# A change to a kernel

A Trainium2 kernel in raw Bass. Each change is traced through the code before it is run; then its result is given, and at the end why.

## The inputs

From the reference program:

~~~python
D_MODEL = 1024
BATCH = 1
SEQ = 1024
DEPTH = 1
MIX_WIDTH = D_MODEL
ATT_WIDTH = MIX_WIDTH // 2
POOL_WIDTH = MIX_WIDTH - ATT_WIDTH
HEAD_DIM = 64
N_Q_HEADS = ATT_WIDTH // HEAD_DIM
N_KV_HEADS = 2
Q_PER_KV = N_Q_HEADS // N_KV_HEADS
KV_WIDTH = N_KV_HEADS * HEAD_DIM
Q_BLOCK = 128
GRID_W = 64
AXIS_ROPE_DIM = HEAD_DIM // 2
ROPE_THETA = 10000.0
POOL_WINDOWS = (2, 4, 8, 16)
N_POOL_GROUPS = len(POOL_WINDOWS)
POOL_GROUP_DIM = POOL_WIDTH // N_POOL_GROUPS
IN_PROJ_WIDTH = ATT_WIDTH + 2 * KV_WIDTH + POOL_WIDTH
D_FF = 2816
CONV_W = 3
N_MOD = 6
EPS = 1e-6
CTX_LEN = 256
W_CONV = 512
W_FNO = 512
N_FGROUPS = 4
N_HEADS = 8
W_ATTN = N_HEADS * HEAD_DIM
WIN_H = 8
WIN_W = 16
Q_BLOCK_W = 16
K_BLOCK_W = 2 * WIN_W
N_BRANCH = 3
NEG_INF = -1e30
D_IN = 4 * W_CONV + 2 * W_FNO + 4 * W_ATTN + N_BRANCH * D_MODEL
KV_LO = 4 * W_CONV + 2 * W_FNO + W_ATTN
KV_HI = KV_LO + 2 * W_ATTN
_drawn_inputs = setup_inputs
def setup_inputs(seed=0):
    out = dict(first_inputs(seed))
    for name, value in second_inputs(seed + 1).items():
        if name != "x":
            out[name + "_2"] = value
    return out
def setup_inputs(seed=0):
    import zlib
    import numpy as np
    out = dict(_drawn_inputs(seed))
    spreads = {}
    factors = {'b_ada': 5.099,
     'norm1_g': 8.0,
     'q_norm_g': 8.0,
     'k_norm_g': 8.0,
     'pool_scale': 2.876,
     'norm2_g': 8.0,
     'conv_b': 8.0,
     'ctx_2': 6.136,
     'c_ctx_2': 2.859,
     'norm_g_2': 3.98,
     'b_ada_2': 8.0,
     'b_in_2': 8.0,
     'b_conv_2': 64.0,
     'rpb_2': 200.0}
    for name, (base, spread) in spreads.items():
        noise = np.random.default_rng([zlib.crc32(name.encode()), seed]).standard_normal(out[name].shape)
        drawn = base * np.exp(spread * noise) if base else spread * noise
        out[name] = __import__('jax').numpy.asarray(drawn.astype(out[name].dtype))
    for name, factor in factors.items():
        out[name] = (out[name] * factor).astype(out[name].dtype)
    return out
~~~

## The kernel

This version passes the check below. Parts that the changes do not touch are left out, as marked.

~~~python
import math
from contextlib import ExitStack, contextmanager
import numpy as np
import concourse.bass as bass
from concourse import mybir
F32 = mybir.dt.float32
F32R = mybir.dt.float32r
ACT = mybir.ActivationFunctionType
ALU = mybir.AluOpType
AX = mybir.AxisListType
P = 128
D = 1024
T = 1024
KD = D // P
TT = T // P
HALF = 512
QT = 256
HD = 64
# ... lines 19 to 22 left out
POOL_W = (2, 4, 8, 16)
# ... lines 24 to 28 left out
NB = GRID // QW
# ... lines 30 to 39 left out
HALVES = (slice(0, HALF), slice(HALF, T))
def norm_step(q, h):
    return 1 if q == 0 else 2 * q + h
# ... lines 43 to 49 left out
IN_ORDER = ("k", "p0", "q0", "p1", "m0", "q1", "p2", "m1", "q2", "p3", "m2", "q3", "m3", "v")
MIX_AT = [IN_ORDER.index(f"m{g}") for g in range(4)]
POOL_AT = [IN_ORDER.index(f"p{g}") for g in range(4)]
TURN_AT = [IN_ORDER.index(name) for name in ("k", "q0", "q1", "q2", "q3")]
# ... lines 54 to 59 stand in the diff
_n = N_OUT1 + KD
for _g in GROUPS:
    N_UP.append(_n)
    N_DOWN.append(_n + 2 * _g)
# ... lines 64 to 71 left out
_VECS = [("b_ada", 48), ("norm1_g", 8), ("pool_scale", 4), ("norm2_g", 8), ("conv_w", 132), ("conv_b", 44),
         ("b_ada_2", 24), ("norm_g_2", 8), ("b_in_2", 64), ("w_conv_2", 12), ("b_conv_2", 4), ("final_g_2", 8),
# ... lines 74 to 78 left out
_CONSTS = [("ident", 128), ("headmean", 128), ("rot", 128), ("headsel", 2), ("one", 1), ("eps", 1), ("zero", 1), ("edge", 64)]
# ... lines 80 to 85 left out
        self.eng, self.sem, self.done, self.before = eng, sem, 0, 0
# ... lines 87 to 98 left out
        self.before, self.done = 0, first + count * each
def build(nc, A, out):
    ctx = ExitStack()
    with ctx:
# ... lines 103 to 105 left out
        def sem(name):
            return ctx.enter_context(nc.semaphore(name))
# ... lines 108 to 119 left out
        EX = [at(f"EX{s}", kb, [P, T]) for s, kb in enumerate((64, 68, 16, 20))]
# ... lines 121 to 130 left out
        ADA2 = [at(f"ADA2{s}", kb, [P, 2, D]) for s, kb in enumerate((8, 152))]
# ... lines 132 to 147 left out
        BIAS = [at(f"BIAS{half}", 4.5 * half, [P, 3, NLOC]) for half in range(2)]
# ... lines 149 to 151 left out
        EX2 = [at(f"EX2{s}", kb, [P, NKEY]) for s, kb in enumerate((112, 114.5, 29.5, 135))]
# ... lines 153 to 171 left out
        S = at("S", 0, [P, KD, T])
        SL = at("SL", 0, [P, KD, T], F32R)
        SH = at("SH", 96, [P, KD, T], F32R)
        XT2 = at("XT2", 32, [P, KD, T])
# ... lines 176 to 179 left out
        C2D = [at(f"C2D{v}", 152 + 4 * v, [P, D]) for v in range(2)]
        ADA4 = [at(f"ADA4{s}", 32 + 16 * s, [P, 4, D]) for s in range(2)]
        WH = [at(f"WH{s}", 168 + 4 * s, [P, KD, P], F32R) for s in range(2)]
        WL = [at(f"WL{s}", 176 + 4 * s, [P, KD, P], F32R) for s in range(2)]
# ... lines 184 to 189 stand in the diff
        CON = at("CON", 200 + 1.5625, [P, NCONST])
        small = 200 + 1.5625 + 1.8125
        MOD1 = at("MOD1", small, [P, 48])
        MOD2 = at("MOD2", small + 0.1875, [P, 24, 2])
# ... lines 194 to 197 left out
        RS = at("RS", small + 0.625, [P, TT])
# ... lines 199 to 205 left out
        SUM = at("SUM", small + 1.46875, [P, 8])
# ... lines 207 to 209 left out
        def vec(name, j=0, w=1):
            c = VCOL[name] + j
            return VEC[:, c:c + w] if isinstance(j, int) else VEC[:, bass.ds(c, w)]
        def con(name, w, j=0):
            return CON[:, CCOL[name] + j:CCOL[name] + j + w]
        ident, one, eps, zero = con("ident", P), con("one", 1), con("eps", 1), con("zero", 1)
        acc = ctx.enter_context(nc.psum_tensor("acc", [P, 2, T], F32))
        turn = ctx.enter_context(nc.psum_tensor("turn", [P, T], F32))
        bank6 = ctx.enter_context(nc.psum_tensor("bank6", [P, HALF], F32))
        bank7 = ctx.enter_context(nc.psum_tensor("bank7", [P, HALF], F32))
        turns = [turn[:, 0:HALF], turn[:, HALF:], bank7[:, :]]
# ... lines 221 to 231 left out
        sd_ready, rs_ready, rb_done = sem("sd_ready"), sem("rs_ready"), sem("rb_done")
# ... lines 233 to 260 left out
            sem("pv2_done"), sem("o2_ready"))
        cbh_ready, cbl_ready = sem("cbh_ready"), sem("cbl_ready")
        dft_in, fold_ready, chan_done, vw_ready, seq_done, sb_ready, y_ready, brh_ready = (
            sem("dft_in"), sem("fold_ready"), sem("chan_done"), sem("vw_ready"), sem("seq_done"), sem("sb_ready"),
# ... lines 265 to 270 stand in the diff
            return slice(k, k + 1) if isinstance(k, int) else bass.ds(k, 1)
        def column(x, c):
            x = x[:, :, :].rearrange("p t h -> p (t h)")
            return x[:, c:c + 1] if isinstance(c, int) else x[:, bass.ds(c, 1)]
        block = ctx.enter_context(nc.Block())
        @block.sync
        def _(sp):
            def load_w(n, slot, name, index, k, first=False):
                if not first:
                    sp.wait_ge(w_split, n - 1)
                sp.dma_start(WF[slot][:, 0:k, :], A[name][index, :, :].rearrange("p (k n) -> p k n", n=P)
                             if isinstance(index, int) else
                             A[name][bass.ds(index, 1), :, :].rearrange("a p (k n) -> (a p) k n", n=P)
# ... lines 284 to 344 left out
            for g, gk in enumerate(GROUPS):
                for s in range(2):
                    load_w(N_UP[g] + s, s, "w8", w8 + s, KD)
                if g == 0:
                    sp.wait_ge(acc_done, N_OUT1 + KD)
                    for v, c in enumerate((C1D, *C2D)):
# ... lines 351 to 382 left out
            def load_bias(it, i):
                head, half = i // 2, i % 2
# ... lines 385 to 388 left out
                sp.dma_start(BIAS[half][:, :, :], src[:, 3 * half:3 * half + 3, :]).then_inc(bias_in[half], 16)
# ... lines 390 to 422 left out
                load_w(N_OUT2 + s, s, "w8", w8 + s, KD)
            sp.wait_ge(acc_done, N_OUT2 - 1)
            sp.dma_start(XT2[:, :, :], out.rearrange("k p t -> p k t")).then_inc(x_back, 16)
            with sp.Fori(1, 4) as it:
# ... lines 427 to 434 stand in the diff
        def _(pool):
            steps = Steps(pool, pool_step)
            def split_w(n, slot, k, first=False):
                pool.wait_ge(w_in[slot], (n - slot) * 8 + 16)
# ... lines 439 to 441 left out
                pool.tensor_tensor(h[:, 0:FEW], f[:, 0:FEW], zero.to_broadcast([P, FEW]), ALU.add).then_inc(w_hi, 1)
                pool.tensor_scalar(h[:, FEW:k * P], f[:, FEW:k * P], 1.0, 1.0, ALU.mult, ALU.mult).then_inc(w_hi, 1)
# ... lines 444 to 449 left out
            def stack_queries(it, s, step, done=None):
# ... lines 451 to 454 left out
                else:
# ... lines 456 to 460 left out
                    pool.tensor_tensor(dst, QL[64 * b:64 * b + 64, :, :],
                                       zero[64 * b:64 * b + 64, :].unsqueeze(2).to_broadcast([HD, 4, P]), ALU.add
                                       ).then_inc(qst_pool, 1)
                    pool.wait_ge(qst_pool, it * 4 + (2 * s + b + 1))
            def normalise(it, u):
                pool.wait_ge(rc_ready, it * 16 + (u + 1))
                x, r = EX[u % 4], RC[:, u % 4:u % 4 + 1]
                pool.tensor_tensor(x[:, 0:FEW], x[:, 0:FEW], r.to_broadcast([P, FEW]), ALU.mult).then_inc(exn_ready, 1)
                pool.tensor_scalar(x[:, FEW:], x[:, FEW:], r, 1.0, ALU.mult, ALU.mult).then_inc(exn_ready, 1)
# ... lines 470 to 496 left out
            for g, gk in enumerate(GROUPS):
# ... lines 498 to 503 left out
            def normalise2(u0, u):
                pool.wait_ge(rc_ready, u0 + (64 + u + 1))
                x, r = EX2[u % 4], RC[:, u % 2:u % 2 + 1]
                pool.tensor_tensor(x[:, 0:FEW], x[:, 0:FEW], r.to_broadcast([P, FEW]), ALU.mult).then_inc(exn2_ready, 1)
                pool.tensor_scalar(x[:, FEW:], x[:, FEW:], r, 1.0, ALU.mult, ALU.mult).then_inc(exn2_ready, 1)
# ... lines 509 to 517 left out
            with pool.Fori(0, 3) as it:
                attend2(it, False)
            attend2(3, True)
            for n0, count, k1 in ((N_F + 2, 3, KD), (N_GF, 16, 4), (N_A, 8, KD), (N_GA, 8, 4), (N_OUT2, 4, KD)):
# ... lines 522 to 527 stand in the diff
                for k in range(k_n):
                    for w, x in ((WH, HCH), (WH, HCL), (WL, HCH)):
                        mm = pe.matmul(context[:, 0:CTX], w[slot][:, k, :], x[:, k, :],
                                       start=(k == 0 and w is WH and x is HCH), stop=(k == k_n - 1 and w is WL))
# ... lines 532 to 557 left out
            def halves_pair(n, q, context=None):
# ... lines 559 to 562 left out
                def products(k, s, h, w, x):
                    return pe.matmul(acc[:, s, HALVES[h]], w[s][:, k, :], x[:, k, HALVES[h]],
# ... lines 565 to 594 left out
            def gemm_by_halves(n, slot, hi, lo, k_n, q):
                pe.wait_ge(w_split, n + 1)
                pe.wait_ge(acc_read, n - 1)
                for h in range(2):
                    for k in range(k_n):
                        for w, x in ((WH, hi), (WH, lo), (WL, hi)):
                            mm = pe.matmul(acc[:, slot, HALVES[h]], w[slot][:, k, :], x[:, k, HALVES[h]],
                                           start=(k == 0 and w is WH and x is hi), stop=(k == k_n - 1 and w is WL))
                        if k == k_n - 1:
                            mm.then_inc(half_done if h == 0 else acc_done, 1)
                        if h == 1 and k == 3:
                            stats(q, SQS, 0)
                        if h == 1 and k == 5:
                            spread_rs(q, 0)
            def gemm(n, slot, hi, lo, k_n=KD, context=None, last_chunk=None):
                pe.wait_ge(w_split, n + 1)
                if not isinstance(n, int) or n >= 2:
                    pe.wait_ge(acc_read, n - 1)
                if context is not None:
                    context_gemm(context, slot, k_n)
# ... lines 615 to 625 left out
            def stats(q, sums, h=None):
                pe.wait_ge(sq_summed, norm_step(q, h))
                for t in token_tiles(h):
                    mm = pe.matmul(bank6[:, t:t + 1], sums[:, P * t:P * t + P], one, start=True, stop=True)
                mm.then_inc(stat_done, 1)
            def spread_rs(q, h=None):
                pe.wait_ge(rs_ready, norm_step(q, h))
                for t in token_tiles(h):
                    mm = pe.transpose(turn[:, P * t:P * t + P], RS[:, t:t + 1].to_broadcast([P, P]), ident)
                mm.then_inc(rb_done, 1)
            pe.wait_ge(consts_in, 32)
            stats(0, SQ1[:, 0, :])
            spread_rs(0)
            def rotate(m):
                n = TURN_AT[m]
                pe.wait_ge(sqh_ready, m + 1)
                if m == 0:
# ... lines 643 to 650 left out
                for c in range(2):
                    mm = pe.matmul(turn[:, HALF * c:HALF * c + HALF], con("rot", P), EV[n % 2][:, HALF * c:HALF * c + HALF],
# ... lines 653 to 656 left out
            for c in range(2):
                mm = pe.matmul(turn[:, HALF * c:HALF * c + HALF], con("headmean", P), CV[0][:, HALF * c:HALF * c + HALF],
# ... lines 659 to 691 left out
            for t in range(TT):
                mm = pe.transpose(turn[:, P * t:P * t + P], VN[:, P * t:P * t + P], ident)
# ... lines 694 to 708 left out
            def attend(it, last):
# ... lines 710 to 720 left out
                for u in range(16):
# ... lines 722 to 725 left out
                    for h in range(2):
                        q = 2 * u + h
                        pe.wait_ge(ptl_ready, now + (h if q >= 2 else h + 1))
                        for k in range(4 * h, 4 * h + 4):
                            mm = pe.transpose(turns[q % 3][:, P * (k % 4):P * (k % 4) + P], EX[u % 4][:, P * k:P * k + P], ident)
# ... lines 731 to 749 left out
            def first_out_tile():
# ... lines 751 to 755 left out
                for h in range(2):
                    order = (4, 5, 6, 7, 0, 1, 2, 3)
                    for k in order:
# ... lines 759 to 761 left out
                        for w, x in ((WH, MH), (WH, ML), (WL, MH)):
                            mm = pe.matmul(acc[:, 0, HALVES[h]], w[0][:, k, :], x[:, k, HALVES[h]],
# ... lines 764 to 778 left out
            for g, gk in enumerate(GROUPS):
# ... lines 780 to 815 left out
            def scores2(it, u):
                j, half, c = u // 8 % 2, u // 4 % 2, u % NB
# ... lines 818 to 832 left out
            def piece(n, slot, ks):
                if 0 in ks:
                    pe.wait_ge(w_split, n + 1)
                for k in ks:
                    for w, x in ((WH, HH), (WH, HL), (WL, HH)):
                        for c in range(2):
                            mm = pe.matmul(turn[:, HALF * c:HALF * c + HALF], w[slot][:, k, :],
# ... lines 840 to 843 left out
            def next_pair(it, u):
                n = it * 4 + (N_ATT2 + 4)
                if u == 1:
                    pe.wait_ge(vtok2_ready, it * 4 + 4)
                    pe.wait_ge(w_split, n + 1)
                    context_gemm(turn, 0)
# ... lines 850 to 857 left out
                elif u == 8:
                    pe.wait_ge(acc_read, n + 2)
                    pe.wait_ge(w_split, n + 3)
                    context_gemm(turn, 0)
# ... lines 862 to 872 left out
            def turn_first(it, u):
# ... lines 874 to 876 left out
                for k in range(4):
                    mm = pe.transpose(bank6[:, P * k:P * k + P], EX2[u % 4][:, P * k:P * k + P], ident)
                mm.then_inc(pt2_done, 1)
            def turn_last(it, u, bank, context=None):
                if bank is bank7:
# ... lines 882 to 884 left out
                mm = pe.transpose(bank[:, 0:P], EX2[u % 4][:, HALF:NKEY], ident)
# ... lines 886 to 888 left out
            def values2(it, u):
                j, half, c = u // 8, u // 4 % 2, u % NB
# ... lines 891 to 895 left out
                for k in range(NKEY // P):
                    kc = 4 * c + half + k if k < 3 else 4 * NB + k - 3
                    mm = pe.matmul(bank7[0:HD, P:2 * P], VTOK2[:, j, kc, :], PT2[u % 2][:, P * k:P * k + P],
                                   start=(k == 0), stop=(k == NKEY // P - 1))
                mm.then_inc(pv2_done, 1)
            def attend2(it, last):
                for u in range(16):
# ... lines 903 to 905 left out
                    if last and u > 0:
                        if u == 1:
                            pe.wait_ge(vtok2_ready, it * 4 + 4)
                        turn_last(it, u, turn)
# ... lines 910 to 915 left out
                    if u == 0:
# ... lines 917 to 919 left out
                        turn_last(it, u, bank7, context=1)
                    elif not last and u < 15:
                        next_pair(it, u)
                        turn_last(it, u, bank7, context=0 if u == 12 else None)
                    elif not last:
                        piece(it * 4 + (N_ATT2 + 7), 1, (6,))
                        turn_last(it, u, bank7)
# ... lines 927 to 931 left out
            halves_pair(N_ATT2, 2, context=bank7)
# ... lines 933 to 948 left out
            def channels(it):
# ... lines 950 to 952 left out
                for i, c in enumerate((COS_C, COS_C, SIN_C, SIN_C)):
                    for t in range(2):
                        pe.matmul(turn[:, QT * i + P * t:QT * i + P * t + P], F4[:, i, P * t:P * t + P], c, start=True, stop=True)
                pe.matmul(bank6[0:1, 0:P], FE[:, QT:QT + 1], COS_C, start=True, stop=True)
                pe.matmul(bank6[:, P:P + 1], COS_C, ALT[:, 2:3], start=True, stop=True).then_inc(chan_done, 1)
            def tokens(it):
                pe.wait_ge(vw_ready, it * 2 + 2)
                for i, bank in enumerate((bank7, bank7, bank6, bank6)):
# ... lines 961 to 987 left out
                    gemm(it * 2 + (N_A + s), s, HH, HL)
            gates(N_GA, BRH, BRL, post_done, N_GA)
            pe.wait_ge(post_done, N_OUT2 - 2)
            residual_tiles(3, N_OUT2, SH, SL, KD, True, last_chunk=N_OUT2)
            stats(3, SQS, 1)
            spread_rs(3, 1)
        @block.scalar
        def _(act):
            steps = Steps(act, act_step)
            def evac_wait(n):
                act.wait_ge(acc_done, n + 1)
                if not isinstance(n, int) or n >= 2:
# ... lines 1000 to 1003 left out
            def square_half(q, h, stream):
                act.wait_ge(half_added, 2 * (q - 1) + h + 1)
                act.activation(turn[:, HALVES[h]], stream[:, KD - 1, HALVES[h]], ACT.Square).then_inc(half_squared, 1)
            def root(q, h=None):
                tiles = slice(0, TT) if h is None else slice(4 * h, 4 * h + 4)
                act.wait_ge(stat_done, norm_step(q, h))
                act.activation(SD[:, tiles], bank6[:, tiles], ACT.Sqrt, bias=eps, scale=1.0 / D).then_inc(sd_ready, 1)
# ... lines 1011 to 1014 left out
            def modulate_by_halves(q, shift):
                for h in range(2):
                    for k in range(KD):
                        act.wait_ge(xn_ready, chunk_base(q) + h * KD + k + 1)
                        act.activation(HH[:, k, HALVES[h]], XN[k % 3][:, HALVES[h]], ACT.Identity, bias=shift(k)
# ... lines 1020 to 1036 left out
            def pool_first(g):
# ... lines 1038 to 1040 left out
                act.activation(PLH[:, :], UP[:, PAD:PAD + T], ACT.Copy).then_inc(plh_ready, 1)
            def stack_keys(kv):
                for b in range(2):
                    act.activation(KSH[64 * b:64 * b + 64, kv, :], KN[64 * kv:64 * kv + 64, :], ACT.Copy).then_inc(kst_act, 1)
            for n in range(N_OUT1 - 1):
# ... lines 1046 to 1050 left out
                if n == MIX_AT[3]:
                    act.activation(MH[:, KD - 1, :], src, ACT.Copy, scale=vec("pool_scale", 3)).then_inc(mixh_ready, 1)
                elif n in POOLS:
                    act.activation(EV[slot][:, :], src, ACT.Copy).then_inc(acc_read, 1)
                elif n in MIXES:
                    g = MIXES[n]
                    act.activation(EV[slot][:, :], src, ACT.Copy, scale=vec("pool_scale", g)).then_inc(acc_read, 1)
                    act.wait_ge(acc_read, n + 1)
                    act.activation(MH[:, 4 + g, :], EV[slot][:, :], ACT.Copy).then_inc(mixh_ready, 1)
                else:
# ... lines 1061 to 1064 left out
                    act.activation(EV[slot][:, :], src, ACT.Copy, scale=vec("k_norm_g" if n == 0 else "q_norm_g")
# ... lines 1066 to 1068 left out
                    act.activation(SUM[:, 7:8], eps, ACT.Copy).then_inc(sqh_ready, 1)
                    if m == 0:
                        act.wait_ge(kms_done, 1)
                        act.activation(CV[1][:, :], turn[:, :], ACT.Sqrt, bias=eps).then_inc(ksd_ready, 1)
# ... lines 1073 to 1075 left out
            act.activation(QSD[:, :, :], bank6[:, 64:64 + TT * NQ].rearrange("p (t h) -> p t h", h=NQ), ACT.Sqrt, bias=eps,
                           scale=1.0 / HD).then_inc(qsd_ready, 1)
            def stack_queries(it, s, steps_now=(0, 1, 2)):
                m = 2 * it + s
                if 0 in steps_now:
# ... lines 1081 to 1083 left out
                    act.activation(QH[:, :, :], QN[:, :, span(it * 256 + 128 * s)], ACT.Copy).then_inc(qh_ready, 1)
                for step in steps_now:
# ... lines 1086 to 1091 left out
                    act.activation(dst, QH[64 * b:64 * b + 64, :, :].bitcast(F32), ACT.Copy).then_inc(qst_act, 1)
            def exponents(it, u):
                act.wait_ge(nb_ready, it * 16 + (u + 1))
                act.activation(EX[u % 4][:, :], acc[:, u % 2, :], ACT.Exp, bias=NBI[:, u % 2:u % 2 + 1],
                               scale=-1.0, accum_out=SUM[:, u % 2:u % 2 + 1]).then_inc(exp_done, 1)
            def attend(it, last):
                for u in range(16):
# ... lines 1099 to 1102 left out
                    for h in range(2):
                        act.wait_ge(pt_done, it * 32 + (2 * u + h + 1))
                        act.activation(PTH[:, 4 * h:4 * h + 4, u % 4, :],
                                       turns[(2 * u + h) % 3].rearrange("p (k q) -> p k q", q=P), ACT.Copy
# ... lines 1107 to 1113 left out
                    if u in (8, 9, 11) and not last:
                        stack_queries(it, 2, ((8, 9, 11).index(u),))
                other_parts(it, 3)
                branch_first(it, 1)
            def other_parts(it, b):
                act.wait_ge(pv_done, it * 8 + (2 * b + 4))
                act.wait_ge(o_ready, it * 4 + (b + 1))
                act.activation(OTMP[0:64, :], bank6[64:128, :], ACT.Copy).then_inc(otmp_ready, 1)
            def branch_first(it, s):
                act.wait_ge(o_ready, it * 4 + (2 * s + 3))
                act.activation(MH[:, 0:4, span(it * 256 + 128 * s)], OT[:, :, :], ACT.Copy).then_inc(mh_ready, 1)
# ... lines 1125 to 1131 left out
            act.activation(VN[:, :], acc[:, 1, :], ACT.Copy).then_inc(acc_read, 1)
            act.wait_ge(vt_done, 1)
            vt = turn[:, :].rearrange("p (a d) -> p a d", d=HD)
            vdst = VTOK[:, :, :, :].rearrange("p t v d -> p (t v) d")
            act.activation(vdst[:, :, 0:HD], vt, ACT.Copy).then_inc(vh_ready, 1)
# ... lines 1137 to 1158 left out
            def gated_chunk(g, it):
                f0 = sum(GROUPS[:g])
                for s in range(2):
# ... lines 1162 to 1165 left out
                    act.activation(EV[s][:, :], acc[:, s, :], ACT.Copy).then_inc(act_step, 1)
# ... lines 1167 to 1170 left out
                act.activation(EV[0][:, :], CV[0][:, :], ACT.Silu).then_inc(silu_done, 1)
                act.wait_ge(gated, it * 3 + (3 * f0 + 3))
                act.activation(GH[:, block_of(it), :], CV[0][:, :], ACT.Copy).then_inc(gh_ready, 1)
            for g, gk in enumerate(GROUPS):
# ... lines 1175 to 1178 left out
                if g == 2:
                    act.wait_ge(cstat_done, 1)
                    act.activation(SD2[:, :], bank6[:, 16:18], ACT.Sqrt, bias=eps, scale=1.0 / D).then_inc(csd_ready, 1)
                with act.Fori(1, gk) as it:
                    gated_chunk(g, it)
                if g == 2:
# ... lines 1185 to 1189 left out
                    act.activation(HCH[:, :, :], CX[:, :, :], ACT.Copy).then_inc(hch_ready, 1)
# ... lines 1191 to 1215 left out
            def keys_high(j, b):
                src = K2[HD * j:HD * j + HD, :]
                act.activation(K2H[HD * b:HD * b + HD, j, :], src[:, 0:T], ACT.Copy)
                act.activation(KC2H[HD * b:HD * b + HD, j, :], src[:, T:], ACT.Copy).then_inc(k2_hi, 1)
            def queries_high(j):
                act.activation(Q2S[0:HD, j, :], Q2[HD * j:HD * j + HD, :], ACT.Copy).then_inc(q2_hi, 1)
            def values_by_key(p, j):
                if isinstance(p, int) and j == 0:
                    act.wait_ge(pt2_done, 1)
                act.activation(VTOK2[:, j, NCH - 2:, :], bank7[:, 3 * P:].rearrange("p (c d) -> p c d", d=HD), ACT.Copy
                               ).then_inc(vtok2_ready, 1)
                act.wait_ge(vt2_done, p * 2 + (j + 1))
                act.activation(VTOK2[:, j, 0:NCH - 2, :], turn[:, :].rearrange("p (c d) -> p c d", d=HD), ACT.Copy
                               ).then_inc(vtok2_ready, 1)
            def turned_first(it, u):
# ... lines 1231 to 1233 left out
                act.activation(PT2[u % 2][:, 0:HALF], bank6[:, :], ACT.Copy).then_inc(pt2_ready, 1)
            def turned_last(it, u, bank):
                act.wait_ge(pt2_done, it * 32 + (2 * u + 3))
                act.activation(PT2[u % 2][:, HALF:NKEY], bank[:, 0:P], ACT.Copy).then_inc(pt2_ready, 1)
            def exponents2(it, u):
                act.wait_ge(nb2_ready, it * 16 + (u + 1))
                act.activation(EX2[u % 4][:, :], acc[:, u % 2, P:P + NKEY], ACT.Exp, bias=NBI[:, u % 2:u % 2 + 1], scale=-1.0,
# ... lines 1241 to 1243 left out
            def next_pair(it, u):
                n, p = it * 4 + (N_ATT2 + 4), it + 1
                if u == 1:
                    act.wait_ge(c2_done, p * 2 + 1)
                    act.wait_ge(k2_split, p * 4)
                    context_keys(p, turn)
                elif u == 3:
                    act.wait_ge(acc_done, n + 1)
                    act.activation(SUM[:, 2:3], eps, ACT.Copy)
                    keys(p, turn[:, :])
# ... lines 1254 to 1258 left out
                elif u == 7:
                    act.wait_ge(acc_done, n + 2)
                    act.wait_ge(q2_split, p * 2)
                    queries(p, turn)
                elif u == 8:
                    act.wait_ge(c2_done, p * 2 + 2)
                    context_values(p, turn)
# ... lines 1266 to 1268 left out
                elif u == 11:
                    act.wait_ge(acc_done, n + 3)
                    act.activation(SUM[:, 3:4], eps, ACT.Copy)
                    local_values(p, turn[:, :])
# ... lines 1273 to 1279 left out
                elif u == 15:
                    queries_high(1)
                    act.wait_ge(acc_done, n + 4)
                    branch_gate(p, turn[:, :])
            def attend2(it, last):
                for u in range(16):
                    turned_first(it, u)
                    if last and u > 0:
                        turned_last(it, u, turn)
                    if u < 14 or not last:
                        exponents2(it, u + 2)
                    if not last or u == 0:
                        turned_last(it, u, bank7)
# ... lines 1293 to 1300 left out
            context_keys(0, bank7)
# ... lines 1302 to 1325 left out
            act.activation(CBH[:, :, :], CBF[:, :, :], ACT.Copy).then_inc(cbh_ready, 1)
            def channels(it):
                act.wait_ge(chan_done, it + 1)
                act.activation(VW[:, :, :], turn[:, :].rearrange("p (c d) -> p c d", d=P), ACT.Copy).then_inc(vw_ready, 1)
                act.activation(VROW[0:1, :], bank6[0:1, 0:P], ACT.Copy)
                act.activation(ALT[:, 3:4], bank6[:, P:P + 1], ACT.Copy).then_inc(vw_ready, 1)
            def tokens(it):
                act.wait_ge(seq_done, it + 1)
                act.activation(SB[:, :], bank6[:, :], ACT.Copy).then_inc(sb_ready, 1)
                act.wait_ge(y_ready, it * 2 + 3)
                act.activation(BRH[:, block_of(it), :], CV[1][:, :], ACT.Copy).then_inc(brh_ready, 1)
            def project(it):
# ... lines 1338 to 1343 left out
                act.activation(EV[0][:, :], acc[:, 0, :], ACT.Identity, bias=b_in(it + 16)).then_inc(acc_read, 1)
# ... lines 1345 to 1347 left out
                act.activation(EV[1][:, :], acc[:, 1, :], ACT.Silu, bias=b_in(it + 20)).then_inc(acc_read, 1)
# ... lines 1349 to 1353 left out
            def gates(n0, b0, last=False):
                with act.Fori(0, KD) as it:
                    n = it * 2 + n0
                    evac_wait(n)
                    act.activation(EV[0][:, :], acc[:, 0, :], ACT.Sigmoid, bias=b_in(it + b0)).then_inc(acc_read, 1)
                    evac_wait(n + 1)
                    act.activation(EV[1][:, :], acc[:, 1, :], ACT.Copy).then_inc(acc_read, 1)
                    if last:
                        act.wait_ge(sums_ready, it + 1)
                        act.activation(SH[:, bass.ds(it, 1), :], S[:, bass.ds(it, 1), :], ACT.Copy).then_inc(sh_ready, 1)
            gates(N_GF, 56 - 8)
            gates(N_GC, 56)
            with act.Fori(0, 4) as it:
                n = it * 4 + N_A
                for j, (s, b0, fn) in enumerate(((0, 0, ACT.Identity), (1, 8, ACT.Identity), (0, 4, ACT.Identity),
                                                 (1, 12, ACT.Silu))):
                    evac_wait(n + j)
                    act.activation(EV[s][:, :], acc[:, s, :], fn, bias=b_in(it + b0)).then_inc(acc_read, 1)
                act.wait_ge(y_ready, it + 10)
# ... lines 1373 to 1380 stand in the diff
            def link(ins):
                steps.did(ins)
                steps.settle()
            def invert(q, h=None):
                tiles = slice(0, TT) if h is None else slice(4 * h, 4 * h + 4)
                dve.wait_ge(sd_ready, norm_step(q, h))
                dve.reciprocal(RS[:, tiles], SD[:, tiles]).then_inc(rs_ready, 1)
            def normed_chunk(q, k, scale):
                if k >= 3:
                    dve.wait_ge(hl_ready, q * KD + k - 2)
                dve.scalar_tensor_tensor(out=XN[k % 3][:, :], in0=XT[:, k, :], scalar=scale, in1=turn[:, :],
                                         op0=ALU.mult, op1=ALU.mult).then_inc(xn_ready, 1)
# ... lines 1393 to 1396 left out
            def add_half(q, h, gate, stream):
                x = stream[:, KD - 1, HALVES[h]]
                dve.scalar_tensor_tensor(out=x, in0=acc[:, 1, HALVES[h]], scalar=gate(KD - 1), in1=x, op0=ALU.mult, op1=ALU.add
                                         ).then_inc(half_added, 1)
            def sum_half(q, h):
                dve.wait_ge(half_squared, 2 * (q - 1) + h + 1)
                dve.tensor_tensor(SQS[:, HALVES[h]], SQS[:, HALVES[h]], turn[:, HALVES[h]], ALU.add).then_inc(sq_summed, 1)
# ... lines 1404 to 1409 left out
            def normed_by_halves(q, n, gate, scale, shift):
                def first(h, k):
                    if k >= 3:
                        dve.wait_ge(hl_ready, chunk_base(q) + h * KD + k - 2)
                    dve.scalar_tensor_tensor(out=XN[k % 3][:, HALVES[h]], in0=XT[:, k, HALVES[h]], scalar=scale(k),
                                             in1=turn[:, HALVES[h]], op0=ALU.mult, op1=ALU.mult).then_inc(xn_ready, 1)
                def second(h, k):
                    dve.wait_ge(hh_ready, chunk_base(q) + h * KD + k + 1)
                    dve.scalar_tensor_tensor(out=HL[:, k, HALVES[h]], in0=XN[k % 3][:, HALVES[h]], scalar=shift(k),
                                             in1=HH[:, k, HALVES[h]].bitcast(F32), op0=ALU.add, op1=ALU.subtract
                                             ).then_inc(hl_ready, 1)
                for h in range(2):
                    dve.wait_ge(rb_done, norm_step(q, h))
# ... lines 1423 to 1433 left out
            def modulation(w, cond, out):
                ins = dve.scalar_tensor_tensor(out=w, in0=w, scalar=1.0, in1=cond[:, :], op0=ALU.mult, op1=ALU.mult, accum_out=out)
# ... lines 1436 to 1451 left out
            for k in range(KD):
# ... lines 1453 to 1455 left out
                both, biases = MOD1[:, k:KD + k + 1:KD], vec("b_ada", 0, 2 * KD)[:, k:KD + k + 1:KD]
                link(dve.tensor_tensor(both, both, biases, ALU.add))
                dve.scalar_tensor_tensor(out=A1[:, k:k + 1], in0=MOD1[:, KD + k:KD + k + 1], scalar=1.0,
                                         in1=vec("norm1_g", k), op0=ALU.add, op1=ALU.mult).then_inc(mods_ready, 1)
                dve.wait_ge(mods_ready, k + 1)
                if k == 0:
                    dve.wait_ge(rb_done, 1)
# ... lines 1463 to 1471 left out
            def rope(n, m):
                dst = KN[:, :] if m == 0 else QN[:, m - 1, :]
                e = EV[n % 2]
# ... lines 1475 to 1481 left out
                steps.did(dve.tensor_tensor(ROPE1[:, :], e[:, :], COS[:, :], ALU.mult))
                dve.wait_ge(rot_done, m + 1)
                link(dve.tensor_tensor(ROPE2[:, :], turn[:, :], SIN[:, :], ALU.mult))
                if m == 0:
                    link(dve.tensor_tensor(ROPE1[:, :], ROPE1[:, :], ROPE2[:, :], ALU.add))
                    dve.tensor_tensor(dst, ROPE1[:, :], CV[1][:, :], ALU.mult).then_inc(post_done, 1)
                else:
                    dve.tensor_tensor(dst, ROPE1[:, :], ROPE2[:, :], ALU.add).then_inc(post_done, 1)
            def mix_second(n, g):
                dve.wait_ge(mixh_ready, g + 1)
                dve.tensor_tensor(ML[:, 4 + g, :], EV[n % 2][:, :], MH[:, 4 + g, :].bitcast(F32), ALU.subtract
                                  ).then_inc(post_done, 1)
            def stack_keys(kv):
                dve.wait_ge(kst_act, 2 * kv + 2)
                for b in range(2):
                    rows = slice(64 * b, 64 * b + 64)
                    dve.tensor_tensor(KSL[rows, kv, :], KN[64 * kv:64 * kv + 64, :], KSH[rows, kv, :].bitcast(F32),
                                      ALU.subtract).then_inc(kst_dve, 1)
            def windows(n, g):
# ... lines 1501 to 1504 left out
                dve.tensor_copy(UP[:, PAD:PAD + T], EV[n % 2][:, :]).then_inc(post_done, 1)
                dve.wait_ge(post_done, n + 1)
                w, half = POOL_W[g], POOL_W[g] // 2
# ... lines 1508 to 1517 left out
                steps.did(dve.tensor_tensor(win[:, PAD:PAD + 8], win[:, PAD:PAD + 8], edge[:, 0:8], ALU.mult))
                link(dve.tensor_tensor(win[:, PAD + T - 8:PAD + T], win[:, PAD + T - 8:PAD + T], edge[:, 8:16], ALU.mult))
                dve.scalar_tensor_tensor(out=UP[:, PAD:PAD + T], in0=win[:, PAD:PAD + T], scalar=1.0 / w, in1=UP[:, PAD:PAD + T],
                                         op0=ALU.mult, op1=ALU.subtract).then_inc(pooled, 1)
# ... lines 1522 to 1526 left out
            def modulation2(w, t, conds, junk):
                if t < 16:
                    link(dve.scalar_tensor_tensor(out=junk[:, :], in0=w, scalar=1.0, in1=conds[1][:, :], op0=ALU.mult, op1=ALU.mult,
# ... lines 1530 to 1610 left out
            def residual_tiles(n0, gate, q=None, arrivals=None, stream=XT, before_last=None):
                def pair(it):
                    for s in range(2):
# ... lines 1614 to 1617 left out
                        dve.scalar_tensor_tensor(out=x, in0=acc[:, s, :], scalar=gate(it * 2 + s), in1=x,
                                                 op0=ALU.mult, op1=ALU.add).then_inc(acc_read, 1)
# ... lines 1620 to 1685 left out
            def gated_chunk(g, it):
# ... lines 1687 to 1694 left out
                dve.tensor_tensor(CV[0][:, :], EV[0][:, :], CV[1][:, :], ALU.mult).then_inc(gated, 1)
# ... lines 1696 to 1748 left out
            def gather2(it, u):
                j, half, c = u // 8, u // 4 % 2, u % NB
# ... lines 1751 to 1754 left out
                grid = branch[:, HALF * half:HALF * half + HALF].rearrange("p (r c) -> p r c", c=GRID)[:, :, QW * c:QW * c + QW]
                dve.tensor_tensor(grid, bank7[0:HD, P:2 * P].rearrange("p (r c) -> p r c", c=QW), grid, ALU.mult
                                  ).then_inc(o2_ready, 1)
            def keys_low(p, j, b):
                dve.wait_ge(k2_hi, p * 4 + (2 * j + b + 1))
                src, rows, hi = K2[HD * j:HD * j + HD, :], slice(HD * b, HD * b + HD), slice(HD * b, HD * b + HD)
# ... lines 1761 to 1804 left out
            def fold(it):
                n, u = it * 2 + N_F, EV[0]
# ... lines 1807 to 1821 left out
            def unfold(it):
                dve.wait_ge(sb_ready, it + 1)
                y = CV[0]
                dve.tensor_tensor(y[:, 0:HALF].rearrange("p (m a) -> p a m", a=2), bank7[:, :].rearrange("p (a m) -> p a m", a=2),
                                  SB[:, :].rearrange("p (a m) -> p a m", a=2), ALU.subtract)
                dve.tensor_tensor(y[:, HALF + 1:T:2], bank7[:, HALF - 1:QT - 1:-1], SB[:, HALF - 1:QT - 1:-1], ALU.add)
                dve.tensor_tensor(y[:, HALF + 2:T:2], bank7[:, QT - 1:0:-1], SB[:, QT - 1:0:-1], ALU.add).then_inc(y_ready, 1)
# ... lines 1829 to 1832 left out
                dve.tensor_tensor(CV[1][:, :], y[:, :], EV[1][:, :], ALU.mult).then_inc(y_ready, 1)
# ... lines 1834 to 1842 left out
            with dve.Fori(0, KD) as it:
                dve.wait_ge(acc_read, it * 2 + (N_GF + 2))
                dve.tensor_tensor(S[:, bass.ds(it, 1), :], EV[0][:, :], EV[1][:, :], ALU.mult).then_inc(post_done, 2)
            def gates(n0, last=False):
                with steps.loop(KD, 1) as it:
                    s = S[:, bass.ds(it, 1), :]
                    dve.wait_ge(acc_read, it * 2 + (n0 + 2))
                    link(dve.tensor_tensor(CV[0][:, :], EV[0][:, :], EV[1][:, :], ALU.mult))
# ... lines 1851 to 1860 left out
            with steps.loop(4, 5) as it:
                n = it * 4 + N_A
                dve.wait_ge(acc_read, n + 2)
                dve.tensor_tensor(CV[1][:, :], EV[0][:, :], EV[1][:, :], ALU.mult).then_inc(post_done, 2)
                dve.wait_ge(post_done, n + 2)
                def tap(i):
                    return vec("w_conv_2", it + 4 * i)
                link(dve.tensor_scalar(CV[0][:, :], CV[1][:, :], tap(1), vec("b_conv_2", it), ALU.mult, ALU.add))
                link(dve.scalar_tensor_tensor(out=CV[0][:, 1:T], in0=CV[1][:, 0:T - 1], scalar=tap(0), in1=CV[0][:, 1:T],
                                              op0=ALU.mult, op1=ALU.add))
                link(dve.scalar_tensor_tensor(out=CV[0][:, 0:T - 1], in0=CV[1][:, 1:T], scalar=tap(2), in1=CV[0][:, 0:T - 1],
                                              op0=ALU.mult, op1=ALU.add))
                dve.wait_ge(acc_read, n + 3)
                link(dve.tensor_tensor(CV[0][:, :], CV[0][:, :], EV[0][:, :], ALU.mult))
                dve.tensor_copy(MX[:, 6:7], eps).then_inc(post_done, 1)
                dve.wait_ge(acc_read, n + 4)
                dve.tensor_tensor(CV[0][:, :], CV[0][:, :], EV[1][:, :], ALU.mult).then_inc(y_ready, 1)
# ... lines 1878 to 1883 left out
            gates(N_GA, last=True)
            dve.wait_ge(x_back, 16)
            def last_gate(k):
                return column_of(MOD2[:, :, 0], k + 16)
# ... lines 1888 to 1901 stand in the diff
    return np.ascontiguousarray(w.reshape(i // P, P, o // P, P).transpose(2, 1, 0, 3)).reshape(o // P, P, -1)
def cols_of(v):
    return np.asarray(v).reshape(-1, P).T
def layout(x):
    f = {k: np.asarray(v) for k, v in x.items()}
    vec = {
# ... lines 1908 to 1910 left out
        "w_conv_2": cols_of(f["w_conv_2"]), "b_conv_2": cols_of(f["b_conv_2"]), "final_g_2": cols_of(f["final_g_2"]),
# ... lines 1912 to 1940 left out
    con[:, CCOL["ident"]:CCOL["ident"] + P] = np.eye(P)
# ... lines 1942 to 1953 left out
    for g, w in enumerate(POOL_W):
# ... lines 1955 to 1964 left out
    for half in range(2):
        qr, kr = 8 * half + query // QW, 4 * half + key // KW
        r0 = np.clip(qr - KH // 2, 0, ROWS - KH)
        row_ok = (kr[None] >= r0[:, None]) & (kr[None] < r0[:, None] + KH)
        for kind, b in enumerate((0, 1, 3)):
# ... lines 1970 to 1974 left out
            bias[:, :, 3 * half + kind] = np.where(ok[None], f["rpb_2"][0][:, dr, dc], np.float32(NEG))
# ... lines 1976 to 1985 left out
    return {
        "ctxT": np.ascontiguousarray(f["ctx_2"][0].T).reshape(KD, P, CTX), "bias": bias, "dft": dft, "w4": w4,
        "xT": np.ascontiguousarray(f["x"][0].T).reshape(KD, P, T),
        "vecs": np.ascontiguousarray(np.concatenate([vec[n] for n, _ in _VECS], axis=1)),
# ... lines 1990 to 2004 left out
~~~

## The check

Each version is built for the chip and then run in the instruction-level simulator with its race detector on. The run must end, and the outputs must be finite and agree with the reference within bounds. A version can fail by a data race, a semaphore race, a deadlock, NaN or inf, wrong values, a read of memory that it has not written, or a refusal by the build. The simulator fills memory that was never written with NaN and refuses most reads of bytes that still belong to an earlier tile.

## Change 1, to the kernel above

~~~diff
--- before.py
+++ after.py
@@ -54,6 +54,8 @@
 MIXES, POOLS = {n: g for g, n in enumerate(MIX_AT)}, {n: g for g, n in enumerate(POOL_AT)}
 TURNS = {n: m for m, n in enumerate(TURN_AT)}
 ADA_LATE, ADA_FFN, PER_CHUNK = list(range(16, 40)), [*range(40, 48), *range(60, 72)], 5
+LAST_BY = (((0, 1, 2, 3, 7), (6, 5, 4)), ((0, 1, 2, 3, 4, 7), (6, 5)))
+LAST_SENT = ((0, 1, 2, 3, 6, 7, 5, 4), (0, 1, 2, 6, 3, 4, 5, 7))
 ADA2_AT = {0: 3, 3: 3, 5: 3, 7: 3}
 ADA2_BEHIND = {7: 3, 8: 4, 9: 5}
 N_UP, N_DOWN = [], []
@@ -184,6 +186,7 @@
         EV = [at(f"EV{s}", 184 + 4 * s, [P, T]) for s in range(2)]
         CV = [at(f"CV{s}", 192 + 4 * s, [P, T]) for s in range(2)]
         XN = (CV[0], CV[1], EV[0])
+        RSS = EV[0]
         KSH = at("KSH", 184, [P, NKV, T], F32R)
         KSL = at("KSL", 192, [P, NKV, T], F32R)
         VEC = at("VEC", 200, [P, NVEC])
@@ -265,6 +268,7 @@
             sem("y_ready"), sem("brh_ready"))
         sums_ready, sh_ready = sem("sums_ready"), sem("sh_ready")
         out_ready, out_sent = sem("out_ready"), sem("out_sent")
+        spread_read, scaled, out_more = sem("spread_read"), sem("scaled"), sem("out_more")
         def span(t):
             return slice(t, t + P) if isinstance(t, int) else bass.ds(t, P)
         def block_of(k):
@@ -427,8 +431,12 @@
                 for s in range(2):
                     load_w(it * 2 + (N_OUT2 + s), s, "w8", it * 2 + (w8 + s), KD)
             for h, half in enumerate(HALVES):
-                for k in range(KD):
-                    sp.wait_ge(out_ready, h * KD + k + 1)
+                for k in LAST_SENT[h]:
+                    mine, other = LAST_BY[h]
+                    if k in mine:
+                        sp.wait_ge(out_ready, h * len(LAST_BY[0][0]) + mine.index(k) + 1)
+                    else:
+                        sp.wait_ge(out_more, h * len(LAST_BY[0][1]) + other.index(k) + 1)
                     sp.dma_start(out[k][:, half], XT2[:, k, half]).then_inc(out_sent, 16)
             sp.wait_ge(out_sent, 32 * KD)
         @block.gpsimd
@@ -522,6 +530,11 @@
                 with pool.Fori(0, count) as it:
                     split_w(it * 2 + n0, 0, KD)
                     split_w(it * 2 + (n0 + 1), 1, k1)
+            for h, half in enumerate(HALVES):
+                pool.wait_ge(spread_read, h + 1)
+                for i, k in enumerate(LAST_BY[h][1]):
+                    pool.wait_ge(scaled, i + 1)
+                    pool.tensor_tensor(XT2[:, k, half], XT2[:, k, half], RSS[:, half], ALU.mult).then_inc(out_more, 1)
         @block.tensor
         def _(pe):
             def context_gemm(context, slot, k_n=KD):
@@ -1373,8 +1386,18 @@
                 act.activation(BRH[:, bass.ds(it, 1), :], CV[0][:, :], ACT.Copy).then_inc(brh_ready, 1)
             gates(N_GA, 40, last=True)
             squares(3, N_OUT2, XT2)
+            def spread_copy(h):
+                act.wait_ge(rb_done, norm_step(3, h))
+                act.activation(RSS[:, HALVES[h]], turn[:, HALVES[h]], ACT.Copy).then_inc(spread_read, 1)
+            def scale_last(k, columns):
+                act.activation(XT2[:, k, columns], XT2[:, k, columns], ACT.Copy, scale=vec("final_g_2", k)).then_inc(scaled, 1)
+            spread_copy(0)
+            scale_last(6, slice(0, T))
             square_half(3, 1, XT2)
+            scale_last(5, slice(0, T))
+            scale_last(4, HALVES[0])
             root(3, 1)
+            spread_copy(1)
         @block.vector
         def _(dve):
             steps = Steps(dve, dve_step)
@@ -1888,14 +1911,14 @@
             residual_tiles(N_OUT2, last_gate, 3, stream=XT2)
             for h, half in enumerate(HALVES):
                 dve.wait_ge(rb_done, norm_step(3, h))
-                for k in range(KD):
+                for i, k in enumerate(LAST_BY[h][0]):
                     dve.scalar_tensor_tensor(out=XT2[:, k, half], in0=XT2[:, k, half], scalar=vec("final_g_2", k),
                                              in1=turn[:, half], op0=ALU.mult, op1=ALU.mult).then_inc(out_ready, 1)
-                    if h == 0 and k == 0:
+                    if h == 0 and i == 1:
                         second_half(3, N_OUT2 + KD - 1, last_gate, XT2)
-                    if h == 0 and k == 2:
+                    if h == 0 and i == 2:
                         sum_half(3, 1)
-                    if h == 0 and k == 6:
+                    if h == 0 and i == 4:
                         invert(3, 1)
 def tiles_of(w):
     i, o = w.shape
~~~

### Trace

1. The hunks, in order.
 - Constants: `LAST_BY` splits the final chunks per half between the vector engine and gpsimd. `LAST_SENT` gives the store order.
 - `RSS = EV[0]`, a name for bytes at KiB 184 to 188.
 - Three semaphores: `spread_read`, `scaled`, `out_more`.
 - SP: stores follow `LAST_SENT`, waiting on `out_ready` or `out_more`.
 - gpsimd: new in-place products of `XT2[:, k, half]` by `RSS[:, half]`.
 - ScalarE: `spread_copy` (turn to `RSS`), `scale_last` in place on `XT2`, placed around `square_half(3, 1, XT2)` and `root(3, 1)`.
 - VectorE: only its share of chunks; `second_half`, `sum_half` and `invert` move to i = 1, 2, 4.

2. Do the store counts match the producers? Half 0: VectorE order 0,1,2,3,7 gives `out_ready` 1 to 5. Gpsimd order 6,5,4 gives `out_more` 1 to 3. SP takes 0,1,2,3 at 1 to 4, chunk 6 at `out_more` 1, chunk 7 at `out_ready` 5, then 5 and 4 at `out_more` 2 and 3. Half 1: `out_ready` = 5 + index + 1, so chunks 0,1,2 at 6,7,8, chunk 6 at `out_more` 4, chunks 3 and 4 at 9 and 10, chunk 5 at `out_more` 5, chunk 7 at 11. Totals are 11 and 5, exactly what is produced. The 16 stores at 16 each give 256, which equals `32 * KD`. Each semaphore has one incrementing engine.

3. Is each chunk scaled exactly once? `scale_last(6, slice(0, T))` and the same for 5 cover both halves; `scale_last(4, HALVES[0])` covers only half 0. Gpsimd handles 6,5,4 in half 0 and 6,5 in half 1. VectorE handles chunk 4 of half 1 with its own `scalar=vec("final_g_2", k)`. Every chunk gets one gain and one inverse root, so the values match the old formula.

4. Does gpsimd read after ScalarE's writes? `pool.wait_ge(scaled, i + 1)` asks 1, 2, 3 for chunks 6, 5, 4, the order in which ScalarE increments. In half 1 it asks 1 and 2 again, already met, and both halves of those chunks were scaled by that increment. `pool.wait_ge(spread_read, h + 1)` orders the matching half of `RSS`. All three operands are in SBUF, which gpsimd needs because it has no PSUM port. Each product touches bytes no other gpsimd product writes, so the cross-core hazard does not arise.

5. Could `scale_last(6)` overwrite chunk 6 while VectorE still adds the residual or before its square? `spread_copy(0)` precedes it and waits for `norm_step(3, 0)` = 6. That count needs `stats(3, SQS, 0)`, which waits for `sq_summed` 6, after the sums over chunks 0 to 6 and half 0 of chunk 7. The same covers chunks 5 and 4. The remaining add touches chunk 7 only.

6. Are the `RSS` bytes free? `EV[0]` was last used by `gates(N_GA, last=True)`, whose results feed the output projection, well before `rb_done` 6. The addresses of `SQS` and the `squares` buffers are left out. The printed `normed_by_halves` already writes `XN[2]` = `EV[0]`, half 0, after the same point of an earlier norm while half 1 statistics are outstanding. The new half 0 copy has that same footprint; the half 1 copy follows `rb_done` 7. The unseen addresses give no printed fault.

7. Can the engines wait in a ring? VectorE scales chunks 0 and 1, then `second_half` raises `half_added` to 6. ScalarE needs only `rb_done` 6 before it reaches `square_half(3, 1)`, which waits for that 6. `half_squared` 6 frees `sum_half` at i = 2; `sq_summed` 7 frees PE `stats`; ScalarE reaches `root(3, 1)` after two scalings that wait for nothing. `sd_ready` 7 frees `invert` at i = 4, present because half 0 has five VectorE chunks. PE spreads to `rb_done` 7, and `spread_copy(1)` and VectorE half 1 continue. There is no cycle.

8. Does the move of chunk 7 break its own order? VectorE multiplies chunk 7 half 0 at i = 4, different columns from the half 1 add. Half 1 comes last, after `half_squared` 6 and `rb_done` 7, so both its add and ScalarE's square are finished.

9. What orders the PSUM accesses of `turn`? Each half has 512 fp32 columns, 2 KiB, one bank. On half 1, ScalarE's square, VectorE's sum and PE's transposes are chained by `half_squared`, `sq_summed` and `rs_ready`. ScalarE's write of half 1 beside VectorE's reads of half 0 hits different banks.

10. The new reader of half 0 is `act.activation(RSS[:, HALVES[h]], turn[:, HALVES[h]], ACT.Copy)`, released by `act.wait_ge(rb_done, norm_step(3, h))`. VectorE's `in1=turn[:, half]` is released by `dve.wait_ge(rb_done, norm_step(3, h))`. At h = 0 both pass on value 6 and stream the same bank over all 128 partitions, hence the same four quadrants. Does any line hold one back? `spread_read` is waited on only by gpsimd. VectorE's first wait on ScalarE in this loop is in `sum_half`, after chunks 0, 1 and 2 and the half add. Nothing orders the copy against the first product.

11. At h = 1 the pattern repeats: both engines wait for `rb_done` 7 and read columns 512 to 1023. ScalarE has finished `root(3, 1)` by then, since `invert` depended on it, so both can start as the count arrives.

12. Is a pair of reads harmless? As to bytes, yes: neither writes `turn`. As to the bank, no: the Trainium skill's PSUM page lists ScalarE read against VectorE read on one bank and quadrant as a collision that raises an error and can return wrong data, and asks for a guard per bank and quadrant. In the printed attention code the bank7 and turn accesses carry waits between engines. Whether the simulator's detector reports a read against a read is not shown.

13. Build rules: the ScalarE scale is a `[P, 1]` column, all operands are fp32, and three more semaphores are a small addition to the total, though that total is not printed. Nothing points to a refusal.

14. Weighing: counts, values, SBUF ordering and liveness close. The unordered ScalarE and VectorE reads of one `turn` bank remain, first at h = 0 and again at h = 1, started by the same increment, so they overlap on ordinary timing. The forecast is a PSUM bank conflict at `spread_copy(0)`; the version would pass only if the detector treats two reads as compatible.

Verdict before the run: it fails with a data race (chance of passing: 46 in 100).

### Result

The version failed with a data race.

~~~text
PsumBankConflict: PSUM bank conflict (core 0): Activation READ(turn) and the earlier DVE READ(turn) both use PSUM bank 4, partitions 0-31, and nothing orders them: the earlier instruction is DVE instruction #1234 and engine Activation is only synchronized with DVE instructions through #1232.
Prior Instruction I-11792 : DVE TensorScalarPtr out=[dt.float32@XT2_131_set+1024:[[8192, 128], [1, 512]]] in=[dt.float32@XT2_131_set+1024:[[8192, 128], [1, 512]], dt.float32@VEC_151_set+357:[[366, 128], [1, 1]], dt.float32@turn_set:[[1024, 128], [1, 512]]] op0=AluOpType.mult reverse0=False op1=AluOpType.mult reverse1=False apply_transpose=False is_tensor_scalar_addr=False is_scalar_tensor_tensor=True is_tensor_tensor_scan=False negate_second_output=False  update:S[out_ready]++1
Current Instruction I-9363 : ACT Activation wait:S[rb_done]>=6 out=[dt.float32@EV0_145_set:[[1024, 128], [1, 512]]] in=[dt.float32@turn_set:[[1024, 128], [1, 512]], 0, 1, 0] func=ActivationFunctionType.Copy  update:S[spread_read]++1
~~~

## Trying a fix

Step 10 names this pair: Activation's `spread_copy(0)`, waiting for `rb_done` 6, against DVE #1234, the chunk 1 product (`XT2` offset 1024), in bank 4; Activation is ordered only through #1232. Step 11 names the twin at h = 1. The vector engine must wait for `spread_read`.

~~~diff
--- before.py
+++ after.py
@@ -1912,4 +1912,5 @@
             for h, half in enumerate(HALVES):
                 dve.wait_ge(rb_done, norm_step(3, h))
+                dve.wait_ge(spread_read, h + 1)
                 for i, k in enumerate(LAST_BY[h][0]):
                     dve.scalar_tensor_tensor(out=XT2[:, k, half], in0=XT2[:, k, half], scalar=vec("final_g_2", k),
~~~

`spread_read` counts 1 and 2, raised only by ScalarE, so each copy ends before the vector engine reads that bank. No ring appears: the first copy needs only `rb_done` 6, and the second follows `root(3, 1)`, which rests on half 0 work alone. The remaining risk is a fault behind this one, such as a left-out use of the `EV[0]` bytes; nothing printed shows it, so a pass is likely. Chance of passing: 88 in 100.

The patched version passed the check.

The run confirms that `spread_read` counts 1 and 2 clear the report and leave no deadlock; the patched version was not run on a chip. The wait cures the fault; the vector engine's products of each half now start only after that half's copy. The h = 1 wait was not tested alone. "rests on half 0 work alone" is false: `root(3, 1)` rests on `square_half(3, 1)` and `sum_half(3, 1)`, which both come before the vector engine's second wait, so there is still no ring. "before the vector engine reads that bank" holds for the products only: `sum_half(3, 1)` reads the half 1 bank before the second copy, and `rb_done` 7 orders those two. "must wait" is too strong: the rule also allows a separate bank.

## Why change 1 failed

The rule is the one on the Trainium skill's PSUM page: a ScalarE read and a VectorE read of one bank and quadrant collide on trn2 when they overlap: an error is raised, and the data read is mostly wrong. On a chip the failing version would risk that error if the reads overlap (not run). Before the change, ScalarE's printed access here was the square of half 1, in the other bank, chained by `half_added` and `half_squared`.

The trace in hindsight. The forecast was right, and by the real cause. Step 10 decided it, and step 12 supplied the rule. Step 10 speaks of the first product, and the message names the second, of chunk 1; the same missing wait leaves both unordered. Step 1 is wrong that `sum_half` moves: at i = 2 of half 0 it still follows the chunk 2 product, as before.

Recounted: `out_ready` 5 + 6 = 11, `out_more` 3 + 2 = 5, 16 stores of 16 make 256, `norm_step` 6 and 7.

The result settles step 12's doubt: the detector does report a read against a read. It leaves step 11's h = 1 pair unshown, and the patched version orders that pair too. Step 6 rested partly on the unseen addresses of `SQS` and the `squares` buffers, step 13 on an unprinted semaphore total. The patched version keeps `RSS` in `EV[0]` and all three new semaphores, and it passed.

To carry over. When a change gives a PSUM bank and quadrant an access from another engine, look for a chain of waits that orders it against the other engine's accesses there, or for a separate bank or quadrant. Two reads that overlap collide on trn2 too, and two readers released by the same semaphore value are not ordered by it.
